# A change to a kernel

A Trainium2 kernel in raw Bass. Each change is traced through the code before it is run; then its result is given, and at the end why.

## The inputs

From the reference program:

~~~python
D_MODEL = 1024
BATCH = 1
SEQ = 512
DEPTH = 1
DEC_BATCH = 8
DEC_SEQ = 8
PAST_LEN = 1024
PAGE_SIZE = 128
POOL_WIDTH = D_MODEL // 2
POOL_WINDOWS = (2, 4, 8, 16)
POOL_GROUPS = len(POOL_WINDOWS)
POOL_GROUP_WIDTH = POOL_WIDTH // POOL_GROUPS
POOL_STATE = max(POOL_WINDOWS) - 1
HEAD_DIM = 64
N_HEADS = (D_MODEL - POOL_WIDTH) // HEAD_DIM
N_KV = 2
REP = N_HEADS // N_KV
NSA_WIDTH = N_HEADS * HEAD_DIM
KV_WIDTH = N_KV * HEAD_DIM
L_CMP = 32
STRIDE = 16
L_SEL = 64
TOP_N = 16
WINDOW = 512
N_BUCKETS = 32
MAX_DIST = 128
D_FF = ((8 * D_MODEL // 3 + 127) // 128) * 128
IN_WIDTH = POOL_WIDTH + NSA_WIDTH + 6 * KV_WIDTH + 3 * N_HEADS
ALPHA = (2.0 * DEPTH) ** 0.25
BETA = (8.0 * DEPTH) ** -0.25
Q_BLOCK = 64
LN_EPS = 1e-5
NEG = -1e30
kernel_name = "hymba_pool_nsa_macaron_decode_step"
~~~

The reference program's inputs, by name, type and shape:

~~~text
x_prompt: float32 [1, 512, 1024]
x_sample: float32 [8, 8, 1024]
c_prompt: float32 [1, 1024]
c_sample: float32 [8, 1024]
cache_k_cmp: float32 [1, 80, 128, 2, 64]
cache_v_cmp: float32 [1, 80, 128, 2, 64]
cache_k_slc: float32 [1, 80, 128, 2, 64]
cache_v_slc: float32 [1, 80, 128, 2, 64]
page_table: int32 [8, 8]
state_k_win: float32 [1, 8, 512, 2, 64]
state_v_win: float32 [1, 8, 512, 2, 64]
state_pool: float32 [1, 8, 15, 512]
w_ada: float32 [1, 1024, 9216]
b_ada: float32 [1, 9216]
ln_gain: float32 [1, 3, 1024]
ln_bias: float32 [1, 3, 1024]
w_ffn1_in: float32 [1, 1024, 5632]
w_ffn1_out: float32 [1, 2816, 1024]
w_ffn2_in: float32 [1, 1024, 5632]
w_ffn2_out: float32 [1, 2816, 1024]
w_in: float32 [1, 1024, 1816]
w_phi_k1: float32 [1, 2048, 64]
w_phi_k2: float32 [1, 64, 64]
w_phi_v1: float32 [1, 2048, 64]
w_phi_v2: float32 [1, 64, 64]
cmp_pos: float32 [1, 32, 64]
w_pool: float32 [1, 4, 128, 128]
pool_scale: float32 [1, 512]
w_out: float32 [1, 1024, 1024]
rel_bias: float32 [8, 32]
~~~

## The kernel

This version passes the check below. Parts that the changes do not touch are left out, as marked.

~~~python
from contextlib import ExitStack
import numpy as np
import concourse.bass as bass
from concourse import mybir
F32 = mybir.dt.float32
F32R = mybir.dt.float32r
I32 = mybir.dt.int32
ALU = mybir.AluOpType
ACT = mybir.ActivationFunctionType
AX = mybir.AxisListType
P = 128
D = 1024
KT = D // P
TP = 512
NB = 8
NI = 8
TS = NB * NI
T = TP + TS
HT = T // 2
NC = 1 + NB
FF = 2816
FT = FF // P
NH, NG, REP, DH = 8, 2, 4, 64
PAST, PAGE = 1024, 128
NPG = PAST // PAGE
WIN = 512
LC, STR = 32, 16
CP = (TP - LC) // STR + 1
CS = (PAST - LC) // STR + 1
# ... lines 30 to 42 left out
WCH = KT * P
OUTK = (8, 7, 7)
# ... lines 45 to 47 left out
CH0, SL0 = {}, {}
_c, _s = 0, [0, 0]
for _n, _k, _a, _b in PHASES:
    CH0[_n], SL0[_n] = _c, tuple(_s)
# ... lines 52 to 55 left out
SHIFT = (0, 24, 48)
SCALE = (8, 32, 56)
GATE = (16, 40, 64)
ACOL = 256
ADA_PRE, ADA_IN, ADA_OUT = 8, FT, 36 - 8 - FT
# ... lines 61 to 66 left out
def build(nc, x_prompt, x_sample, c_prompt, c_sample, cache_k_cmp, cache_v_cmp, cache_k_slc, cache_v_slc,
# ... lines 68 to 72 left out
    ds = bass.ds
    with ExitStack() as ctx:
# ... lines 75 to 78 left out
        XT = sb("XT", [P, KT, T])
        RAW = sb("RAW", [P, 2, WCH])
        WH = sb("WH", [P, 2, WCH], F32R)
        WL = sb("WL", [P, 2, WCH], F32R)
        AW = sb("AW", [P, 2, WCH])
        ADA = sb("ADA", [P, 72, NC])
        PV = sb("PV", [P, PV_N])
        CT = sb("CT", [P, KT, 32])
        SEL = sb("SEL", [P, NC])
# ... lines 88 to 90 left out
        IX = sb("IX", [1, NB * NPG], I32)
        T2 = sb("T2", [P, 2, T])
        RSUM = sb("RSUM", [P, P])
        COV = sb("COV", [P, NBLK])
        JV = sb("JV", [P, NBLK - 3])
# ... lines 96 to 101 stand in the diff
        HH = sb("HH", [P, FT, T], F32R, over)
        HL = sb("HL", [P, FT, T], F32R, over)
        over.close()
        AR2N, AR1N = 2 * KT * T, 2 * FT * T
        AR2 = sb("AR2", [P, AR2N])
        AR1 = sb("AR1", [P, AR1N])
        def carve(ar, size, sizes):
            at, out = 0, {}
            for name, n in sizes:
                out[name] = ar[:, at:at + n]
                at += n
# ... lines 113 to 121 stand in the diff
        BTD = nc.dram_tensor("bt_dram", [NH, BTW], F32, kind="Internal").ap()
        BWD = nc.dram_tensor("bw_dram", [NH, BWW], F32, kind="Internal").ap()
        raw_full = [sem("raw_full0"), sem("raw_full1")]
        hi_done = sem("hi_done")
        split_done = sem("split_done")
        chunk_mm = sem("chunk_mm")
        slot_free = [sem("slot_free0"), sem("slot_free1")]
        ada_full = [sem("ada_full0"), sem("ada_full1")]
        apre_full = [sem(f"apre_full{n}") for n in range(ADA_PRE)]
        ada_mm = sem("ada_mm")
        ada_s = sem("ada_s")
        ada_sum = sem("ada_sum")
# ... lines 134 to 145 left out
        x_t = sem("x_t")
# ... lines 147 to 162 left out
        u_split = sem("u_split")
# ... lines 164 to 173 left out
        def load_chunk(sp, n, slot, parts):
            sp.wait_ge(split_done, n + 1)
            for dst, src in parts:
                sp.dma_start(dst, src).then_inc(raw_full[slot], 16)
# ... lines 178 to 180 left out
        for ph, k, _a2, _b2 in PHASES:
            if k:
                RF0[ph] = tuple(tot)
                for j in range(k):
                    tot[(CH0[ph] + j) % 2] += 16 * DMAS[ph]
        def landed(ph, slot, k):
            return RF0[ph][slot] + 16 * DMAS[ph] * (k + 1)
        def hi(act, n, slot, full):
            act.wait_ge(raw_full[slot], full)
            act.wait_ge(chunk_mm, n + 1)
            nc.scalar.activation(WH[:, slot, :], RAW[:, slot, :], ACT.Copy).then_inc(hi_done, 1)
        def lo(dve, n, slot):
# ... lines 193 to 206 stand in the diff
                                                  R[:, k, h * HT:(h + 1) * HT], start=(k == 0 and q == 0),
# ... lines 208 to 213 stand in the diff
                if made is not None:
                    pe.wait_ge(u_split, made + k + 1)
                for q, (W, R) in enumerate(((WH, RH), (WH, RL), (WL, RH))):
                    for h in range(2):
                        mm = nc.tensor.matmul(ps[:, 2 * uslot + h, 0:HT], W[:, wslot, k * P:(k + 1) * P],
                                              R[:, k0 + k, h * HT:(h + 1) * HT],
                                              start=(first and k == 0 and q == 0),
                                              stop=(last and k == nk - 1 and q == 2))
            mm.then_inc(chunk_mm, 1)
        def next_chunk(ph, j):
# ... lines 224 to 229 left out
        def split_args(ph, j, it=None, per=0):
            n = CH0[ph] + j
            slot = n % 2
            k = (j - (slot - CH0[ph]) % 2) // 2
            full = landed(ph, slot, k)
            if it is not None:
                n = n + it * per
                full = full + it * (16 * DMAS[ph] * (per // 2))
            return n, slot, full
        AFTER = ("ffn1_in", "w_in", "ffn2_in")
        UCNT = (0, 1, 3)
        def mod_dve(m, i):
            buf = T2[:, m % 2, :]
            if m >= 2:
                nc.vector.wait_ge(u_split, KT * UCNT[i] + m - 1)
# ... lines 245 to 248 left out
            sc = ADA[:, SCALE[i] + m, 1:NC].unsqueeze(2).to_broadcast([P, NB, NI])
# ... lines 250 to 252 left out
            nc.vector.tensor_tensor(us, us, sh, ALU.add).then_inc(u32_ready, 1)
        def mod_lo(dve, m, i):
            dve.wait_ge(uh_done, KT * UCNT[i] + m + 1)
            nc.vector.tensor_tensor(UL[:, m, :], T2[:, m % 2, :], UH[:, m, :].bitcast(F32),
                                    ALU.subtract).then_inc(u_split, 1)
        def mod_hi(act, m, i):
            act.wait_ge(u32_ready, KT * i + m + 1)
            nc.scalar.activation(UH[:, m, :], T2[:, m % 2, :], ACT.Copy).then_inc(uh_done, 1)
        SQ = AR2[:, 0:KT * T].rearrange("p (m t) -> p m t", m=KT)
        def ln_pe(pe, i):
            s0, s1 = SL0[f"ln{i}"]
            pe.wait_ge(sum_ready, i + 1)
            pe.wait_ge(slot_free[0], s0 + 1)
# ... lines 266 to 268 left out
            pe.wait_ge(slot_free[1], s1 + 1)
# ... lines 270 to 275 left out
        def add_squares(dve, i, m):
            dve.wait_ge(sq_ready, KT * i + m + 2)
            nc.vector.tensor_tensor(SQ[:, m, :], SQ[:, m, :], SQ[:, m + 1, :], ALU.add).then_inc(sq_added, 1)
        def ln_dve(dve, i, mod):
            dve.wait_ge(stat_mm, i + 1)
            nc.vector.tensor_scalar(tok2(MU[:, :]), psv(0), 1.0 / D, None, ALU.mult).then_inc(slot_free[0], 1)
            nc.vector.drain()
            for m in range(KT):
                nc.vector.tensor_tensor(XT[:, m, :], XT[:, m, :], MU[:, :], ALU.subtract).then_inc(centered, 1)
# ... lines 285 to 292 left out
            r.then_inc(slot_free[1], 1)
            nc.vector.drain()
            for m in range(KT + 1):
                if m < KT:
                    nc.vector.tensor_tensor(XT[:, m, :], XT[:, m, :], RS[:, :], ALU.mult).then_inc(normed, 1)
                if mod is not None and m >= 1:
                    mod_lo(dve, m - 1, mod)
        def ln_act(act, i, mod):
            for m in range(KT):
                act.wait_ge(centered, KT * i + m + 1)
                nc.scalar.activation(SQ[:, m, :], XT[:, m, :], ACT.Square).then_inc(sq_ready, 1)
# ... lines 304 to 309 left out
            for m in range(KT):
# ... lines 311 to 316 left out
                if m >= 2:
                    act.wait_ge(u_split, KT * UCNT[mod] + m - 1)
# ... lines 319 to 323 left out
                nc.scalar.activation(UH[:, m, TP:T], T2[:, m % 2, TP:T], ACT.Copy).then_inc(uh_done, 1)
        def ln_pool(pool, i, mod):
            for m in range(KT):
                pool.wait_ge(normed, KT * i + m + 1)
                if m >= 2:
                    pool.wait_ge(u_split, KT * UCNT[mod] + m - 1)
                xs = XT[:, m, TP:T].rearrange("p (b t) -> p b t", b=NB)
                us = T2[:, m % 2, TP:T].rearrange("p (b t) -> p b t", b=NB)
                sc = ADA[:, SCALE[mod] + m, 1:NC].unsqueeze(2).to_broadcast([P, NB, NI])
# ... lines 333 to 335 left out
                nc.gpsimd.tensor_tensor(us, us, sh, ALU.add).then_inc(us_ready, 1)
                pool.wait_ge(xn_read, KT * i + m + 1)
                nc.gpsimd.tensor_scalar(XT[:, m, :], XT[:, m, :], PV[:, PV_G + 8 * i + m:PV_G + 8 * i + m + 1],
                                        PV[:, PV_B + 8 * i + m:PV_B + 8 * i + m + 1], ALU.mult, ALU.add).then_inc(ln_out, 1)
        def residual(dve, m, s, gate, count):
# ... lines 341 to 347 left out
            nc.vector.tensor_tensor(buf[:, TP:T].rearrange("p (b t) -> p b t", b=NB),
                                    ps[:, 2 * s + 1, TP - HT:HT].rearrange("p (b t) -> p b t", b=NB),
                                    g[:, 0, 1:NC].unsqueeze(2).to_broadcast([P, NB, NI]),
                                    ALU.mult).then_inc(slot_free[s], 1)
            nc.vector.drain()
            nc.vector.scalar_tensor_tensor(out=XT[:, ds(m, 1), :], in0=XT[:, ds(m, 1), :], scalar=ALPHA,
                                           in1=buf.unsqueeze(1), op0=ALU.mult, op1=ALU.add)
            nc.vector.drain()
            nc.vector.tensor_tensor(RS[:, :].unsqueeze(1), RS[:, :].unsqueeze(1), XT[:, ds(m, 1), :], ALU.add)
        def ffn_pe(pe, i):
            a, b = f"ffn{i}_in", f"ffn{i}_out"
            def in_body(it, first):
                for j in range(4):
                    s = j % 2
# ... lines 362 to 369 stand in the diff
                            ada_part(pe, n, j // 2, 0)
                            ada_part(pe, n, j // 2, 1)
                            ada_add(pe, n - 1, 1 - j // 2, 4, it * (4 * NC) + (j // 2) * 2 * NC)
            in_body(0, True)
            with pe.Fori(1, FT // 2) as it:
                in_body(it, False)
            if i == 1:
                ada_add(pe, ADA_PRE + ADA_IN - 1, 1, 4, 2 * ADA_IN * NC)
            pe.wait_ge(hl_done, FT * i + 1)
            def out_body(it, ada):
                for s in range(2):
                    pe.wait_ge(slot_free[s], SL0[b][s] + 1 + it)
                    k0 = 0
# ... lines 383 to 397 left out
        def ffn_act(act, i):
# ... lines 399 to 404 left out
            for j in range(4):
                q = 4 * (FT // 2 - 1) + j
                ph, k = next_chunk(a, q)
# ... lines 408 to 418 left out
        def in_act(act, i, a, it, j, nxt):
# ... lines 420 to 424 left out
            if j % 2 == 0:
                act.wait_ge(chunk_mm, CH0[a] + it * 4 + (j + 3))
                nc.scalar.activation(tok2(MU[:, :]), psv(0), ACT.Silu).then_inc(slot_free[0], 1)
            else:
                act.wait_ge(slot_free[1], SL0[a][1] + 2 + it * 2 + j // 2)
                nc.scalar.activation(HH[:, ds(f, 1), :], T2[:, 0, :].unsqueeze(1), ACT.Copy).then_inc(hh_done, 1)
            if i == 1 and j == 3:
                ada_copy(act, it * 2 + (ADA_PRE + 1), 1, 1)
        def in_dve(dve, i, a, it, j, nxt):
# ... lines 434 to 436 left out
            if j % 2 == 1:
                dve.wait_ge(slot_free[0], SL0[a][0] + 2 + it * 2 + j // 2)
                dve.wait_ge(chunk_mm, CH0[a] + it * 4 + (j + 3))
                dve.wait_ge(hl_done, FT * (i - 1) + 1 + f)
                nc.vector.tensor_tensor(tok2(T2[:, 0, :]), tok2(MU[:, :]), psv(1), ALU.mult).then_inc(slot_free[1], 1)
                dve.wait_ge(hh_done, FT * (i - 1) + 1 + f)
                nc.vector.tensor_tensor(HL[:, ds(f, 1), :], T2[:, 0, :].unsqueeze(1),
                                        HH[:, ds(f, 1), :].bitcast(F32), ALU.subtract).then_inc(hl_done, 1)
        def ffn_dve(dve, i):
# ... lines 446 to 461 left out
            def out_body(it, nxts):
                for s in range(2):
                    for c in range(3):
                        nx = nxts(3 * s + c)
                        if nx:
                            lo(dve, nx[0], nx[1])
                    residual(dve, it * 2 + s, s, 0 if i == 1 else 2, CH0[b] + it * 6 + (3 * s + 2 + 3))
                nc.vector.drain()
            with dve.Fori(0, KT // 2 - 1) as it:
                out_body(it, lambda j: split_args(b, j + 1, it, 6))
            out_body(KT // 2 - 1, lambda j: (lambda q: split_args(*q) if q else None)(
                next_chunk(b, 6 * (KT // 2 - 1) + j)))
            nc.vector.drain()
# ... lines 475 to 490 stand in the diff
            def out_body(it, ada):
                for j in range(6):
                    slot = (CH0[b] + j) % 2
                    c = j % 3
                    k0, nk = sum(OUTK[:c]), OUTK[c]
                    load_chunk(sp, CH0[b] + it * 6 + j, slot,
                               [(RAW[:, slot, 0:nk * P].rearrange("p (k n) -> p k n", k=nk),
                                 w2v[:, k0:k0 + nk, ds((it * 2 + j // 3) * P, P)])])
                    if ada and j % 3 == 1:
                        ada_load(sp, it * 2 + (j // 3 + ADA_PRE + ADA_IN), 0)
# ... lines 501 to 506 left out
        wav = w_ada[0].rearrange("(k p) n -> p k n", p=P)
        def ada_load(sp, n, half):
            sp.wait_ge(ada_mm, n * 2 + (half + 1))
            sp.dma_start(AW[:, half, :].rearrange("p (k n) -> p k n", k=4),
                         wav[:, 4 * half:4 * half + 4, ds(n * ACOL, ACOL)]).then_inc(ada_full[half], 16)
        def ada_part(pe, n, odd, half, pre=None):
            if half == 0:
                pe.wait_ge(ada_s, n + 1)
            if pre is None:
                pe.wait_ge(ada_full[half], (n - ADA_PRE) * 16 + 16)
                src = AW[:, half, :]
            else:
                pe.wait_ge(apre_full[n], 16)
                src = pre[:, half * 4 * ACOL:(half + 1) * 4 * ACOL]
            for k in range(4):
                mm = nc.tensor.matmul(ps[32 * k:32 * k + 32, 6 + odd, 0:ACOL], CT[:, 4 * half + k, :],
# ... lines 523 to 538 stand in the diff
                                    PV[:, dst:dst + n].unsqueeze(2).to_broadcast([P, n, NC]), ALU.add)
            nc.vector.drain()
        def ada_fold(i):
            g = PV[:, PV_G + 8 * (i - 1):PV_G + 8 * i].unsqueeze(2).to_broadcast([P, KT, NC])
            b = PV[:, PV_B + 8 * (i - 1):PV_B + 8 * i].unsqueeze(2).to_broadcast([P, KT, NC])
            sc, sh = (ADA[:, q[i]:q[i] + KT, :] for q in (SCALE, SHIFT))
            tmp = MU[:, 0:KT * NC].rearrange("p (t c) -> p t c", c=NC)
            nc.vector.tensor_tensor(tmp, sc, b, ALU.mult)
            nc.vector.drain()
            nc.vector.tensor_tensor(sh, sh, tmp, ALU.add)
            nc.vector.tensor_tensor(sc, sc, g, ALU.mult)
            nc.vector.drain()
        def ada_evac_in(dve):
            dve.wait_ge(ada_sum, 2 + ADA_PRE + 1 + ADA_IN)
# ... lines 553 to 557 left out
        def ada_evac_out(dve):
            dve.wait_ge(ada_sum, 2 + ADA_PRE + 1 + ADA_IN + ADA_OUT)
# ... lines 560 to 569 left out
        QT = v1["QT"].rearrange("p (m t) -> p m t", m=15)
        NAT = v1["NAT"].rearrange("p (t n) -> p t n", t=5)
        NATP = v1["PX"][:, 0:1024].rearrange("p (t n) -> p t n", t=2)
        MKC, MVC, MKS, MVS, MKW, MVW, MG = 8, 9, 10, 11, 12, 13, 14
# ... lines 574 to 577 left out
        def win_parts(slot, c0, c1):
            wv = w_in[0].rearrange("(k p) n -> p k n", p=P)
            dst = RAW[:, slot, :].rearrange("p (k n) -> p k n", k=KT)
            return [(dst[:, :, 0:64], wv[:, :, c0]), (dst[:, :, 64:128], wv[:, :, c1])]
        NATG = []
# ... lines 583 to 587 left out
        def attn_sp(sp):
            a = "w_in"
            n0 = CH0[a]
            def columns(it, at, j, c0, c1, b):
                load_chunk(sp, it * 2 + (n0 + at + j), (n0 + j) % 2, win_parts((n0 + j) % 2, ds(c0, 64), ds(c1, 64)))
                if b is not None:
                    sp.wait_ge(chunk_mm, 2 + CH0["w_in"])
# ... lines 595 to 597 left out
            for kv, w1 in enumerate((w_phi_k1, w_phi_v1)):
                sp.dma_start(WPHI[:, kv], w1[0].rearrange("(l p) h -> p l h", p=P)).then_inc(phi_full, 16)
# ... lines 600 to 614 left out
            slot = n0 % 2
            dst = RAW[:, slot, :].rearrange("p (k n) -> p k n", k=KT)
# ... lines 617 to 620 left out
            def out_load(q, j):
                slot = (n0 + j) % 2
                cols = ds((q + j) * P, P)
                dst = RAW[:, slot, :].rearrange("p (k n) -> p k n", k=KT)
# ... lines 625 to 631 left out
            sp.dma_start(POSN[0:LP, :], cmp_pos[0].rearrange("(l q) d -> l (q d)", q=2)).then_inc(pos_in, 16)
            sp.dma_start(SPN[0:NB * PST, :], state_pool[0].rearrange("b t n -> (b t) n")).then_inc(spn_in, 16)
            sp.wait_ge(phi_zero, 1)
            for W2, src in ((W2K, w_phi_k2), (W2V, w_phi_v2)):
                for g in range(2):
                    sp.dma_start(W2[64 * g:64 * g + 64, 64 * g:64 * g + 64], src[0]).then_inc(phi2_full, 16)
# ... lines 638 to 641 left out
            for h in (0, 4):
                sp.dma_start(GS[:, h:h + 4, :], bass.AP(BTD.tensor, 1 + h * BTW, [[1, P], [BTW, 4], [1, 512]])).then_inc(gs_in, 16)
            sp.wait_ge(conv_done, 2)
            for b in range(2):
                sp.dma_start(AWF[64 * b:64 * b + 64, 0:PAST + NI],
                             bass.AP(BTD.tensor, EOFF - 7, [[BTW, NH], [1, NI], [1, PAST + NI]])).then_inc(sb_in, 16)
                sp.dma_start(AWF[64 * b:64 * b + 64, 1032:1032 + WIN + NI],
                             bass.AP(BWD.tensor, EOFF - 7, [[BWW, NH], [1, NI], [1, WIN + NI]])).then_inc(sb_in, 16)
            sp.wait_ge(kv_out, 16 * KV_STORES)
            sp.wait_ge(rev_done, 2)
            for c, src in enumerate((s_vs[0], s_vw[0, :, WIN - NI:WIN])):
                sp.dma_start(VNW[0:NI, :, c, :], src.rearrange("b i g d -> i b (g d)")).then_inc(vnw_in, 16)
            sp.wait_ge(gd_out, 48)
            with nc.allow_non_contiguous_dma(reason="a few gates"):
                for b in range(2):
                    for c in range(3):
                        sp.dma_start(GR[64 * b:64 * b + 64, :, c:c + 1],
                                     bass.AP(GD.tensor, c * NB * 64 + b * 64, [[1, 64], [128, 4], [1, 1]])).then_inc(gr_in, 16)
            sp.wait_ge(vc_ready, 1)
            with sp.Fori(0, 4) as it:
                sp.wait_ge(sk_t, it * 6 + 6)
                for b in range(2):
# ... lines 664 to 666 left out
                    sp.dma_start(KWN[:, b], state_k_win[0, ds(it * 2 + b, 1)].rearrange("a (j p) g d -> p (a j) (g d)", p=P)).then_inc(kwn_full, 16)
# ... lines 668 to 670 left out
        def attn_pool(pool):
            pool.wait_ge(ix_in, 16)
            pool.wait_ge(chunk_mm, 2 + CH0["w_in"])
# ... lines 674 to 684 left out
            for c in range(3):
                pool.dma_start(GD[c].rearrange("b h i -> h b i"),
                               QT[NH * c:NH * c + NH, MG, TP:T].rearrange("h (b i) -> h b i", b=NB)).then_inc(gd_out, 16)
# ... lines 688 to 692 left out
            for k, (dp, dsm) in enumerate(((p_kc, s_kc), (p_vc, s_vc), (p_ks, s_ks), (p_vs, s_vs), (p_kw, s_kw), (p_vw, s_vw))):
# ... lines 694 to 699 left out
                pool.dma_start(row.rearrange("b t g d -> b t (g d)"), NAT[0:TS, 4, c:c + P]).then_inc(kv_out, 16)
            for dst, src in ((s_kw, state_k_win), (s_vw, state_v_win)):
                pool.dma_start(dst[0, :, 0:WIN - NI].rearrange("b t g d -> b (t g d)").rearrange("b (x y) -> b x y", y=1024),
                               src[0, :, NI:WIN].rearrange("b t g d -> b (t g d)").rearrange("b (x y) -> b x y", y=1024)).then_inc(kv_out, 16)
# ... lines 704 to 707 left out
            pool.dma_start(s_pool[0, :, PST - NI:PST], NATP[0:TS, 1, :]).then_inc(natp_out, 16)
# ... lines 709 to 717 left out
            for g, w in enumerate(POOLW):
# ... lines 719 to 738 left out
                nc.gpsimd.tensor_tensor(us, ns_[:, :, PST:23], us, ALU.subtract).then_inc(pooled, 1)
            with pool.Fori(0, REP) as it:
                for g in range(NG):
# ... lines 742 to 745 left out
                    nc.gpsimd.tensor_tensor(o, o, TMPO[g][:, 1], ALU.add).then_inc(added[g], 1)
# ... lines 747 to 750 left out
            with pool.Fori(0, 4) as it:
# ... lines 752 to 755 left out
                nc.gpsimd.tensor_copy(KTW[:, :, WIN:WIN + NI],
                                      QT[:, MKW, ds(it * 16 + TP, 16)].rearrange("p (b i) -> p b i", b=2)).then_inc(sq_copy, 1)
                pool.wait_ge(sav_done, it + 1)
                for b in range(2):
                    pool.dma_start(VWN[:, b], state_v_win[0, ds(it * 2 + b, 1)].rearrange("a (j p) g d -> p (a j) (g d)", p=P)).then_inc(vwn_full, 16)
# ... lines 761 to 770 left out
        def nat_pe(pe, k0, k1):
            for k in range(k0, k1):
                t, tiles, dst = NATG[k]
# ... lines 774 to 779 left out
        def nat_act(act, k0, k1):
            for k in range(k0, k1, 2):
                t, tiles, dst = NATG[k]
# ... lines 783 to 785 left out
        def nat_dve(dve, k0, k1):
            for k in range(k0 + 1, k1, 2):
                t, tiles, dst = NATG[k]
# ... lines 789 to 791 left out
        def attn_pe(pe):
# ... lines 793 to 913 left out
            def turn_keys(it):
                pe.wait_ge(ksn_full, it * 256 + 256)
                pe.wait_ge(kwn_full, it * 32 + 32)
                for k in range(6):
                    pe.wait_ge(sk_a, it * 6 + (k + 1))
                    for j in range(4):
                        src = KSN[:, k // 2, 4 * (k % 2) + j, :] if k < 4 else KWN[:, k - 4, j, :]
                        mm = nc.tensor.transpose(ps[:, 4 + k % 2, j * P:(j + 1) * P], src, IDN[:, :])
                    mm.then_inc(sk_t, 1)
            def pair_pe(it, last):
# ... lines 924 to 942 left out
                nc.tensor.matmul(ps[:, 6, 128:128 + NBLK], SPC[0:CS, :], COV[0:CS, :], start=True, stop=True).then_inc(im1, 1)
                pe.wait_ge(im_ready, it + 1)
                nc.tensor.matmul(ps[:, 6, 160:160 + NBLK], RSUM[:, :], IM[:, :], start=True, stop=True).then_inc(im2, 1)
                for k, (eng_sem, cnt, cols) in enumerate(((sp_win, 1, [XW0 + j * P for j in range(4)]),
# ... lines 947 to 991 left out
            with pe.Fori(0, 4) as it:
                for j in range(2):
                    pe.wait_ge(slot_free[j], SL0[a][j] + 1 + it)
                    product(pe, it * 2 + (CH0[a] + j), (CH0[a] + j) % 2, j, 0, KT, UH, UL, True, True,
                            made=2 * KT if j == 0 else None)
        def attn_act(act):
            a = "w_in"
            def evac(m, s, scale, n):
                act.wait_ge(chunk_mm, n + 3)
                dst = QT[:, ds(m, 1), :].rearrange("p a (h t) -> p (a h) t", h=2)
                nc.scalar.activation(dst, psv(s), ACT.Copy, scale=scale).then_inc(slot_free[s], 1)
# ... lines 1003 to 1006 left out
            for m0, its, scale in ((4, 2, QSC), (8, 3, 1.0)):
                with act.Fori(0, its) as it:
                    for j in range(2):
                        n, slot, full = split_args(a, m0 + j + 1, it, 2)
# ... lines 1011 to 1013 left out
            act.wait_ge(chunk_mm, CH0[a] + 14 + 3)
            nc.scalar.activation(tok2(QT[0:24, MG, :]), ps[0:24, 0:2, 0:HT], ACT.Sigmoid).then_inc(slot_free[0], 1)
# ... lines 1016 to 1020 left out
            nc.scalar.activation(GN.rearrange("p c h t -> p (c h) t"),
                                 ps[:, 4, 0:P].rearrange("p (t n) -> p n t", t=4)[:, 0:24, :], ACT.Copy).then_inc(gn_ready, 1)
            act.wait_ge(spn_t, 1)
            nc.scalar.activation(EXS.rearrange("p g b t -> p (g b t)"), ps[:, 6, 0:480], ACT.Copy).then_inc(exs_ready, 1)
# ... lines 1025 to 1029 left out
            nc.scalar.activation(G[:, 0:4, :], GS[:, 0:4, ::-1], ACT.Copy).then_inc(rev_done, 1)
# ... lines 1031 to 1044 left out
            nc.scalar.activation(WBI[:, :], AWF[:, 1032:1032 + WIN + NI][:, ::-1], ACT.Copy).then_inc(rev_done, 1)
# ... lines 1046 to 1048 left out
            nc.scalar.activation(PTC[:, 0:4, :].rearrange("p h n -> p (h n)"), ps[:, 2, :], ACT.Copy).then_inc(cpt_a, 1)
            with act.Fori(0, REP) as it:
                for i in range(16):
# ... lines 1052 to 1056 left out
                    if i % 2 == 1:
                        k = i - 1
                        nk = (item(k)[1] + 1) * P
                        act.wait_ge(t_done, it * 16 + (k + 5))
                        act.wait_ge(av_done, it * 16 + (k + 1))
                        nc.scalar.activation(PT[:, 0, 0:nk], ps[:, 4, 0:nk], ACT.Copy).then_inc(pt_a, 1)
            for r in range(2):
                act.wait_ge(o_t, r + 1)
                nc.scalar.activation(QT[:, 4 + r, 0:TP], ps[:, r, :], ACT.Copy).then_inc(o_a, 1)
# ... lines 1066 to 1070 left out
            def keys(it):
                act.wait_ge(ss_mm, it + 1)
                for k in range(6):
                    act.wait_ge(sk_t, it * 6 + (k + 7))
                    dst = KTS[:, k // 2, 512 * (k % 2):512 * (k % 2) + 512] if k < 4 else KTW[:, k - 4, 0:512]
                    nc.scalar.activation(dst, ps[:, 4 + k % 2, :], ACT.Copy).then_inc(sk_a, 1)
            def pair_act(it, load, last):
# ... lines 1078 to 1082 left out
                nc.scalar.activation(SPC[0:CS, :], ps[0:CS, 6, 0:P], ACT.Copy).then_inc(spc_ev, 1)
# ... lines 1084 to 1087 left out
                nc.scalar.activation(SPT[:, 0:512], ps[:, 4, :], ACT.Copy).then_inc(sp_a, 1)
# ... lines 1089 to 1094 left out
                nc.scalar.activation(SPT[:, 1024:1536], ps[:, 4, :], ACT.Copy).then_inc(sp_a, 1)
# ... lines 1096 to 1113 left out
            for m in range(KT):
                nc.scalar.activation(UH[:, m, :], QT[:, m, :], ACT.Copy).then_inc(uh_done, 1)
            for j in range(8):
                hi(act, *split_args(*next_chunk("w_out", j)))
        def attn_dve(dve):
            a = "w_in"
            for j in range(1, 15):
                n, slot, _f = split_args(*next_chunk(a, j))
# ... lines 1122 to 1152 left out
            nc.vector.tensor_reduce(SUMC[:, :, :], PCX[:, :, :, :], AX.X, ALU.add)
# ... lines 1154 to 1156 left out
                                           op0=ALU.is_lt, op1=ALU.mult).then_inc(cp_ready, 1)
            nc.vector.drain()
            nc.vector.tensor_tensor(WC[:, :, :], WC[:, :, :], GN[:, 0], ALU.mult)
            dve.wait_ge(cpt, 2)
# ... lines 1161 to 1167 stand in the diff
                nc.vector.tensor_tensor(ONAT[:, t, :].rearrange("p (r g n) -> p r g n", r=REP, g=NG),
                                        ps[:, 4 + t, :].rearrange("p (r g n) -> p r g n", r=REP, g=NG),
                                        WC[:, :, t].rearrange("p (g r) -> p r g", g=NG).unsqueeze(3).to_broadcast([P, REP, NG, DH]),
                                        ALU.mult).then_inc(on_init, 1)
            nc.vector.drain()
            with dve.Fori(0, REP) as it:
# ... lines 1174 to 1182 left out
                def evac(i):
                    nk = (item(i)[1] + 1) * P
                    dve.wait_ge(t_done, it * 16 + (i + 5))
                    dve.wait_ge(av_done, it * 16 + (i + 1))
                    nc.vector.tensor_copy(PT[:, 1, 0:nk], ps[:, 5, 0:nk]).then_inc(pt_d, 1)
# ... lines 1188 to 1191 left out
                nc.vector.tensor_copy(QS.unsqueeze(1), QT[:, ds(it + 5, 1), 0:TP]).then_inc(qs_ready, 1)
                evac(15)
                for g in range(NG):
                    dve.wait_ge(av_done, it * 16 + (17 + g))
                nc.vector.reciprocal(MU[:, 32:48], MU[:, 16:32])
                nc.vector.drain()
                for g in range(NG):
# ... lines 1199 to 1204 stand in the diff
                                            WGT[:, g].unsqueeze(3).to_broadcast([P, 2, 4, DH]), ALU.mult).then_inc(comb[g], 1)
            for r in range(2, 4):
                dve.wait_ge(o_t, r + 1)
                nc.vector.tensor_copy(QT[:, 4 + r, 0:TP], ps[:, r, :]).then_inc(o_d, 1)
# ... lines 1209 to 1212 left out
            nc.vector.memset(SX[:, XC0 + CS:XC0 + P], 0.0)
            dve.wait_ge(gr_in, 96)
            nc.vector.drain()
            with dve.Fori(0, 4) as it:
# ... lines 1217 to 1219 left out
                nc.vector.tensor_reduce(NMC, SX[:, XC0:XC0 + CS], AX.X, ALU.min).then_inc(scx, 1)
# ... lines 1221 to 1271 left out
                nc.vector.tensor_tensor(OW[:, 0:DH], OW[:, 0:DH], SO[:, 2], ALU.add).then_inc(ow_ready, 1)
                nc.vector.drain()
            for m in range(KT):
                dve.wait_ge(uh_done, KT * 2 + m + 1)
                nc.vector.tensor_tensor(UL[:, m, :], QT[:, m, :], UH[:, m, :].bitcast(F32), ALU.subtract).then_inc(u_split, 1)
            nc.vector.memset(RS[:, :], 0.0)
            nc.vector.drain()
            dve.wait_ge(ln_out, KT)
            for j in range(8):
                n, slot, _f = split_args(*next_chunk("w_out", j))
                lo(dve, n, slot)
                residual(dve, j, j % 2, 1, CH0["w_out"] + j + 3)
            nc.vector.drain()
# ... lines 1285 to 1291 stand in the diff
        oPM = 15 * T + NB * PAST - 4 * LP * 32
        PM = AR1[:, oPM:oPM + 4 * LP * 32].rearrange("p (v g l n) -> p v g l n", v=2, g=NG, l=LP)
        v3 = carve(AR2, AR2N, [("SBI", PAST + NI), ("WBI", WIN + NI), ("KSN", 2 * PAST), ("KWN", 2 * WIN), ("VWN", 2 * WIN),
                               ("KTS", 2 * (PAST + NI)), ("KTW", 2 * (WIN + NI))])
        SBI, WBI = v3["SBI"], v3["WBI"]
        KSN = v3["KSN"].rearrange("p (b j n) -> p b j n", b=2, j=NPG)
        KWN = v3["KWN"].rearrange("p (b j n) -> p b j n", b=2, j=4)
        VWN = v3["VWN"].rearrange("p (b j n) -> p b j n", b=2, j=4)
        KTS = v3["KTS"].rearrange("p (b t) -> p b t", b=2)
        KTW = v3["KTW"].rearrange("p (b t) -> p b t", b=2)
# ... lines 1302 to 1353 left out
        pooled = sem("pooled")
# ... lines 1355 to 1423 left out
                mm.then_inc(kt_t, 1)
        def conv_pe(pe, kv):
            pe.wait_ge(kt_a, 8 * kv + 10)
            pe.wait_ge(kt_d, 8 * kv + 10)
# ... lines 1428 to 1434 stand in the diff
                for q in range(2):
                    src = QT[64 * g:64 * g + 64, MKC + kv, :]
                    src = bass.AP(src.tensor, src.offset + q, [list(src.ap[0]), [2, LP], [STR, CP]])
                    dst = PM[64 * q:64 * q + 64, kv, g, :, 0:CP]
                    if kv:
                        nc.scalar.activation(dst, src, ACT.Copy)
                    else:
                        nc.vector.tensor_copy(dst, src)
            for g in range(NG):
                if kv:
                    nc.scalar.activation(PM[:, kv, g, :, CP], ps[:, 5, 0:LP], ACT.Copy).then_inc(pm_ready, 1)
                else:
                    nc.vector.tensor_copy(PM[:, kv, g, :, CP], ps[:, 5, 0:LP]).then_inc(pm_ready, 1)
        def compress_evac(eng, kv, q):
            for b in range(NB):
                eng.wait_ge(kt_t, 8 * kv + b + 1)
# ... lines 1451 to 1457 stand in the diff
                        ev = nc.vector.tensor_copy(dst, src)
                ev.then_inc((kt_a, kt_d)[q], 1)
        def key_page(eng, it, b, j):
            page = eng.value_load(IX[0:1, ds(it * 16 + (b * NPG + j), 1)], min_val=0, max_val=79)
            eng.dma_start(KSN[:, b, j, :], cache_k_slc[0, ds(page, 1)].rearrange("a p g d -> (a p) (g d)")).then_inc(ksn_full, 16)
# ... lines 1463 to 1478 left out
        def _(sp):
            sp.dma_start(CN[0:1, :], c_prompt).then_inc(c_in, 16)
            sp.dma_start(CN[1:NC, :], c_sample).then_inc(c_in, 16)
            for at, src in ((PV_BADA, b_ada[0].rearrange("(t p) -> t p", p=P)),
                            (PV_G, ln_gain[0].rearrange("s (t p) -> (s t) p", p=P)),
                            (PV_B, ln_bias[0].rearrange("s (t p) -> (s t) p", p=P)),
                            (PV_PS, pool_scale[0].rearrange("(t p) -> t p", p=P))):
                sp.dma_start(PVN[at:at + src.shape[0], :], src).then_inc(vec_in, 16)
            for t in range(4):
                sp.dma_start(XN[:, t, :], x_prompt[0, t * P:(t + 1) * P, :]).then_inc(x_in, 16)
# ... lines 1489 to 1497 stand in the diff
            for t in range(5):
                sp.wait_ge(y_a, t + 1)
                sp.wait_ge(y_d, t + 1)
                dst = y_p[0, t * P:(t + 1) * P, :] if t < 4 else y_s.rearrange("b t n -> (b t) n")
                sp.dma_start(dst, YN[0:P if t < 4 else TS, t, :]).then_inc(y_out, 16)
# ... lines 1503 to 1558 left out
        def _(act):
            act.sem_inc(kt_a, 2)
            act.sem_inc(ada_s, 2)
            act.sem_inc(sk_a, 2)
            act.sem_inc(so_a, 1)
            act.wait_ge(c_in, 32)
            nc.scalar.activation(CSL[0:NC, :], CN[0:NC, :], ACT.Silu).then_inc(c_silu, 1)
            act.wait_ge(c_t, 1)
# ... lines 1567 to 1583 stand in the diff
            ln_act(act, 0, 1)
            attn_act(act)
            ln_act(act, 1, 2)
            ffn_act(act, 2)
            ln_act(act, 2, None)
            for t in range(5):
                n = P if t < 4 else TS
                act.wait_ge(y_t, t + 1)
                nc.scalar.activation(YN[0:n, t, 0:512], ps[0:n, 2 * t % 8, :], ACT.Copy).then_inc(y_a, 1)
        @block.tensor
        def _(pe):
            pe.sem_inc(chunk_mm, 2)
            pe.sem_inc(ada_mm, 2)
            pe.sem_inc(ada_sum, 2)
# ... lines 1598 to 1611 left out
            for f in range(KT):
                s = f % 2
                pe.wait_ge(slot_free[s], f // 2 + 1)
                for t in range(4):
                    nc.tensor.transpose(ps[:, 2 * s, t * P:(t + 1) * P], XN[:, t, f * P:(f + 1) * P], IDN[:, :])
                nc.tensor.transpose(ps[:, 2 * s + 1, 0:TS], XN[0:TS, 4, f * P:(f + 1) * P],
# ... lines 1618 to 1629 stand in the diff
            ln_pe(pe, 1)
            ffn_pe(pe, 2)
            ln_pe(pe, 2)
            for s in range(2):
                pe.wait_ge(slot_free[s], SL0["y"][s] + 1)
            def y_tile(t, m):
                n = P if t < 4 else TS
                return nc.tensor.transpose(ps[0:n, 2 * t % 8 + m // 4, (m % 4) * P:(m % 4 + 1) * P],
                                           XT[:, m, t * P:t * P + n], IDN[:, :])
# ... lines 1639 to 1651 left out
        def _(dve):
# ... lines 1653 to 1657 left out
            dve.sem_inc(comb[1], 1)
            dve.sem_inc(sx_slc, 1)
            dve.sem_inc(so_comb, 1)
            dve.sem_inc(slot_free[0], 1)
            dve.sem_inc(slot_free[1], 1)
# ... lines 1663 to 1681 stand in the diff
            ln_dve(dve, 1, 2)
            ffn_dve(dve, 2)
            ln_dve(dve, 2, None)
            for t in range(5):
                n = P if t < 4 else TS
                dve.wait_ge(y_t, t + 1)
                nc.vector.tensor_copy(YN[0:n, t, 512:D], ps[0:n, 2 * t % 8 + 1, :]).then_inc(y_d, 1)
_INS = ['x_prompt', 'x_sample', 'c_prompt', 'c_sample', 'cache_k_cmp', 'cache_v_cmp', 'cache_k_slc', 'cache_v_slc',
        'page_table', 'state_k_win', 'state_v_win', 'state_pool', 'w_ada', 'b_ada', 'ln_gain', 'ln_bias',
        'w_ffn1_in', 'w_ffn1_out', 'w_ffn2_in', 'w_ffn2_out', 'w_in', 'w_phi_k1', 'w_phi_k2', 'w_phi_v1', 'w_phi_v2',
# ... lines 1692 to 1712 left out
~~~

## The check

Each version is built for the chip and then run in the instruction-level simulator with its race detector on. The run must end, and the outputs must be finite and agree with the reference within bounds. A version can fail by a data race, a semaphore race, a deadlock, NaN or inf, wrong values, a read of memory that it has not written, or a refusal by the build. The simulator fills memory that was never written with NaN and refuses most reads of bytes that still belong to an earlier tile. The race detector takes semaphore waits and drains, with what follows from them, as order. Queue order serves between TensorE's matmuls and transposes, except in the row-tile case below; on another engine it does not order a compute instruction's write after an earlier compute instruction's read, whatever the distance. It also counts as data races, when nothing orders them, two engines on one PSUM bank and 32-partition quadrant, reads included; two matmuls from different row tiles of one tiling mode into one bank and quadrant; and two Pool instructions in which different Q7 cores both read or both write the same 16 partitions, the cores being counted from each operand's start partition. A wait on an engine's compute instruction covers its earlier compute instructions. Most reads of SBUF or PSUM bytes last written under another tensor's name are refused, padding included.

## Change 1, to the kernel above

~~~diff
--- before.py
+++ after.py
@@ -96,6 +96,7 @@
         RCN = sb("RCN", [P, PST])
         MU = sb("MU", [P, T])
         RS = sb("RS", [P, T])
+        ADS = RS[:, 0:2 * ACOL]
         over = ExitStack()
         UH = sb("UH", [P, KT, T], F32R, over)
         UL = sb("UL", [P, KT, T], F32R, over)
@@ -113,9 +114,10 @@
             assert at <= size, (at, size)
             return out
         v0 = carve(AR1, AR1N, [("XN", 5 * D), ("CN", D), ("CSL", D), ("PVN", P), ("TAB", NBKT), ("BT", BTW), ("BW", BWW),
-                               ("AP", ADA_PRE * 1024)])
-        AP1, AP2 = (v.rearrange("p (s n) -> p s n", n=KT * ACOL) for v in (v0["AP"], AR2[:, 0:ADA_PRE * 1024]))
-        APRE = [(AP1, AP2)[n % 2][:, n // 2, :] for n in range(ADA_PRE)]
+                               ("AP", (ADA_PRE - 1) * KT * ACOL)])
+        AP = v0["AP"].rearrange("p (s n) -> p s n", n=KT * ACOL)
+        APRE = [AP[:, n, :] for n in range(ADA_PRE - 1)] + [AW[:, :, :].rearrange("p s n -> p (s n)")]
+        PRE = [c for q in range(ADA_PRE // 2) for c in (q, q + ADA_PRE // 2)]
         XN = v0["XN"].rearrange("p (t n) -> p t n", t=5)
         CN, CSL, PVN, TAB, BT, BW = (v0[k] for k in ("CN", "CSL", "PVN", "TAB", "BT", "BW"))
         ps = ctx.enter_context(nc.psum_tensor("ps", [P, 8, 512], F32))
@@ -193,14 +195,16 @@
             dve.wait_ge(hi_done, n + 1)
             nc.vector.tensor_tensor(WL[:, slot, :], RAW[:, slot, :], WH[:, slot, :].bitcast(F32),
                                     ALU.subtract).then_inc(split_done, 1)
-        def first_pair(pe, ph, made):
+        def first_begin(pe, ph):
             pe.wait_ge(split_done, CH0[ph] + 1 + 3)
             for s in range(2):
                 pe.wait_ge(slot_free[s], SL0[ph][s] + 1)
-            for k in range(KT):
-                pe.wait_ge(u_split, made + k + 1)
-                for s in range(2):
-                    w = (CH0[ph] + s) % 2
+        def first_step(pe, ph, made, k0, nk):
+            for s in range(2):
+                w = (CH0[ph] + s) % 2
+                for k in range(k0, k0 + nk):
+                    if s == 0:
+                        pe.wait_ge(u_split, made + k + 1)
                     for q, (W, R) in enumerate(((WH, UH), (WH, UL), (WL, UH))):
                         for h in range(2):
                             mm = nc.tensor.matmul(ps[:, 2 * s + h, 0:HT], W[:, w, k * P:(k + 1) * P],
@@ -208,6 +212,11 @@
                                                   stop=(k == KT - 1 and q == 2))
                     if k == KT - 1:
                         mm.then_inc(chunk_mm, 1)
+        def first_pair(pe, ph, made):
+            first_begin(pe, ph)
+            for k in range(KT - 2):
+                first_step(pe, ph, made, k, 1)
+            first_step(pe, ph, made, KT - 2, 2)
         def product(pe, n, wslot, uslot, k0, nk, RH, RL, first, last, made=None):
             pe.wait_ge(split_done, n + 3)
             for k in range(nk):
@@ -362,8 +371,8 @@
                     if not first or j > 1:
                         pe.wait_ge(slot_free[s], SL0[a][s] + 1 + it * 2 + j // 2)
                         product(pe, CH0[a] + it * 4 + j, (CH0[a] + j) % 2, s, 0, KT, UH, UL, True, True)
-                    elif j == 0:
-                        first_pair(pe, a, KT * (0 if i == 1 else 3))
+                    elif j == 0 and i == 2:
+                        first_pair(pe, a, KT * 3)
                     if i == 1:
                         n = it * 2 + (j // 2 + ADA_PRE)
                         if j % 2 == 1:
@@ -475,16 +484,26 @@
             dve.sem_inc(sum_ready, 1)
             if i == 1:
                 ada_evac_out(dve)
+        def ffn_in_load(sp, i, it, j, w1):
+            a = f"ffn{i}_in"
+            slot = (CH0[a] + j) % 2
+            col = (it * 2 + j // 2) * P + (j % 2) * FF
+            load_chunk(sp, CH0[a] + it * 4 + j, slot,
+                       [(RAW[:, slot, :].rearrange("p (k n) -> p k n", k=KT),
+                         w1[0].rearrange("(k p) n -> p k n", p=P)[:, :, ds(col, P)])])
         def ffn_sp(sp, i, w1, w2):
             a, b = f"ffn{i}_in", f"ffn{i}_out"
-            w1v = w1[0].rearrange("(k p) n -> p k n", p=P)
             w2v = w2[0].rearrange("(k p) n -> p k n", p=P)
-            with sp.Fori(0, FT // 2) as it:
+            if i == 1:
                 for j in range(4):
-                    slot = (CH0[a] + j) % 2
-                    col = (it * 2 + j // 2) * P + (j % 2) * FF
-                    load_chunk(sp, CH0[a] + it * 4 + j, slot,
-                               [(RAW[:, slot, :].rearrange("p (k n) -> p k n", k=KT), w1v[:, :, ds(col, P)])])
+                    if j >= 2:
+                        ffn_in_load(sp, 1, 0, j, w1)
+                    if j % 2 == 1:
+                        ada_load(sp, j // 2 + ADA_PRE, 0)
+                        ada_load(sp, j // 2 + ADA_PRE, 1)
+            with sp.Fori(1 if i == 1 else 0, FT // 2) as it:
+                for j in range(4):
+                    ffn_in_load(sp, i, it, j, w1)
                     if i == 1 and j % 2 == 1:
                         ada_load(sp, it * 2 + (j // 2 + ADA_PRE), 0)
                         ada_load(sp, it * 2 + (j // 2 + ADA_PRE), 1)
@@ -523,16 +542,16 @@
                                       src[:, k * ACOL:(k + 1) * ACOL], start=(half == 0), stop=(half == 1),
                                       tile_position=(0, 32 * k))
             mm.then_inc(ada_mm, 1)
-        def ada_add(pe, n, odd, bank, col):
+        def ada_add(pe, n, odd, bank, col, src=T2[:, 1, 0:2 * ACOL]):
             pe.wait_ge(ada_s, n + 3)
             for c in range(2):
-                mm = nc.tensor.matmul(ps[:, bank, ds(col + c * NC, NC)], T2[:, 1, odd * ACOL + c * P:odd * ACOL + (c + 1) * P],
+                mm = nc.tensor.matmul(ps[:, bank, ds(col + c * NC, NC)], src[:, odd * ACOL + c * P:odd * ACOL + (c + 1) * P],
                                       SEL[:, :], start=True, stop=True)
             mm.then_inc(ada_sum, 1)
-        def ada_copy(act, n, odd, late):
+        def ada_copy(act, n, odd, late, dst=T2[:, 1, 0:2 * ACOL]):
             act.wait_ge(ada_mm, n * 2 + 4)
             act.wait_ge(ada_sum, n + 1 + late)
-            nc.scalar.activation(T2[:, 1, odd * ACOL:(odd + 1) * ACOL], ps[:, 6 + odd, 0:ACOL], ACT.Copy).then_inc(ada_s, 1)
+            nc.scalar.activation(dst[:, odd * ACOL:(odd + 1) * ACOL], ps[:, 6 + odd, 0:ACOL], ACT.Copy).then_inc(ada_s, 1)
         def ada_evac(dst, bank, c0, n):
             nc.vector.tensor_tensor(ADA[:, dst:dst + n, :],
                                     ps[:, bank, c0:c0 + n * NC].rearrange("p (t c) -> p t c", c=NC),
@@ -1161,7 +1180,6 @@
             nc.vector.tensor_copy(PTC[:, 4:8, :].rearrange("p h n -> p (h n)"), ps[:, 3, :]).then_inc(cpt_d, 1)
             nc.vector.drain()
             nc.vector.tensor_copy(QS, QT[:, 4, 0:TP]).then_inc(qs_ready, 1)
-            dve.wait_ge(pooled, 4)
             for t in range(4):
                 if t == 0:
                     dve.wait_ge(ocm, 1)
@@ -1199,6 +1217,7 @@
                     nc.vector.tensor_tensor(WGT[:, g], WGT[:, g], GN[:, 1:3, ds(it + 4 * g, 1), :].rearrange("p c a t -> p c (a t)"),
                                             ALU.mult)
                 nc.vector.drain()
+                dve.wait_ge(pooled, 4)
                 for g in range(NG):
                     dve.wait_ge(added[g], it + 1)
                     nc.vector.tensor_tensor(TMPO[g], ps[:, 6 + g, :].rearrange("p (c t n) -> p c t n", c=2, t=4),
@@ -1285,7 +1304,7 @@
             dve.sem_inc(sum_ready, 1)
         v2 = carve(AR2, AR2N, [("KT8", NB * PAST), ("W2K", P), ("W2V", P), ("POSN", P), ("HG", 536)])
         LP = LC // 2
-        KT8 = v2["KT8"].rearrange("p (g b t) -> p g b t", g=NG, b=NB)
+        KT8 = v2["KT8"].rearrange("p (g b l j) -> p g b l j", g=NG, b=NB, l=8)
         W2K, W2V, POSN, HG = (v2[k] for k in ("W2K", "W2V", "POSN", "HG"))
         WPHI = AW[:, :, :].rearrange("p v (l n) -> p v l n", l=LP)
         PG = AR1[:, 15 * T:15 * T + 2 * NB * PAST].rearrange("p (s j n) -> p s j n", s=2 * NB, j=NPG // 2)
@@ -1428,7 +1447,7 @@
             for l in range(LP):
                 for g in range(NG):
                     mm = nc.tensor.matmul(ps[64 * g:64 * g + 64, 4 + kv, 0:NB * CS], WPHI[:, kv, l, :],
-                                          KT8[:, g, :, l:l + 8 * (CS - 1) + 1:8], start=(l == 0), stop=(l == LP - 1))
+                                          KT8[:, g, :, l % 8, l // 8:l // 8 + CS], start=(l == 0), stop=(l == LP - 1))
             mm.then_inc(conv_done, 1)
         def prompt_blocks(eng, kv):
             for g in range(NG):
@@ -1451,7 +1470,8 @@
                 if kv:
                     eng.wait_ge(conv_done, 1)
                 for g in range(NG):
-                    dst, src = KT8[64 * q:64 * q + 64, g, b, :], ps[64 * g:64 * g + 64, 2 * (b % 2) + q, :]
+                    dst = KT8[64 * q:64 * q + 64, g, b]
+                    src = ps[64 * g:64 * g + 64, 2 * (b % 2) + q, :].rearrange("p (j l) -> p l j", l=8)
                     if q == 0:
                         ev = nc.scalar.activation(dst, src, ACT.Copy)
                     else:
@@ -1489,9 +1509,12 @@
             sp.dma_start(XN[0:TS, 4, :], x_sample.rearrange("b t n -> (b t) n")).then_inc(x_in, 16)
             sp.dma_start(TAB[0:NH, :], rel_bias).then_inc(tab_in, 16)
             sp.dma_start(IX[:, :], page_table.rearrange("(a b) n -> a (b n)", a=1)).then_inc(ix_in, 16)
-            for n in range(ADA_PRE):
+            for n, c in enumerate(PRE):
                 sp.dma_start(APRE[n].rearrange("p (k n) -> p k n", k=KT),
-                             wav[:, :, n * ACOL:(n + 1) * ACOL]).then_inc(apre_full[n], 16)
+                             wav[:, :, c * ACOL:(c + 1) * ACOL]).then_inc(apre_full[n], 16)
+                if n == 1:
+                    for j in range(2):
+                        ffn_in_load(sp, 1, 0, j, w_ffn1_in)
             ffn_sp(sp, 1, w_ffn1_in, w_ffn1_out)
             attn_sp(sp)
             ffn_sp(sp, 2, w_ffn2_in, w_ffn2_out)
@@ -1567,17 +1590,20 @@
             act.wait_ge(consts, 1)
             nc.scalar.activation(CT[:, :, 0:NC], ps[:, 6, 0:KT * NC].rearrange("p (k c) -> p k c", c=NC),
                                  ACT.Copy).then_inc(ct_ready, 1)
-            for f in range(KT):
-                s = f % 2
+            for f in range(0, KT, 2):
                 act.wait_ge(x_t, f + 1)
-                nc.scalar.activation(XT[:, f, 0:TP], ps[:, 2 * s, :], ACT.Copy)
-                nc.scalar.activation(XT[:, f, TP:T], ps[:, 2 * s + 1, 0:TS], ACT.Copy).then_inc(slot_free[s], 1)
-            with act.Fori(0, ADA_PRE // 2) as it:
+                nc.scalar.activation(XT[:, f, 0:TP], ps[:, 0, :], ACT.Copy)
+                nc.scalar.activation(XT[:, f, TP:T], ps[:, 1, 0:TS], ACT.Copy).then_inc(slot_free[0], 1)
+            for q in range(ADA_PRE // 2):
                 for n in range(2):
-                    ada_copy(act, it * 2 + n, n, 0)
-            for j in range(2):
-                hi(act, *split_args("ffn1_in", j))
-            for m in range(KT):
+                    ada_copy(act, 2 * q + n, n, 0, ADS)
+                if q == 0:
+                    for j in range(2):
+                        hi(act, *split_args("ffn1_in", j))
+                else:
+                    for m in (2 * q - 2, 2 * q - 1):
+                        mod_hi(act, m, 0)
+            for m in (KT - 2, KT - 1):
                 mod_hi(act, m, 0)
             act.wait_ge(bt_out, 32)
             ffn_act(act, 1)
@@ -1618,12 +1644,19 @@
                                     IDN[0:TS, 0:TS]).then_inc(x_t, 1)
             pe.wait_ge(ct_ready, 1)
             pe.wait_ge(consts, 2)
-            for n in range(ADA_PRE):
-                for j in range(2):
-                    ada_part(pe, n, n % 2, j, APRE[n])
-                if n:
-                    ada_add(pe, n - 1, (n - 1) % 2, 5, (n - 1) * 2 * NC)
-            ada_add(pe, ADA_PRE - 1, 1, 5, (ADA_PRE - 1) * 2 * NC)
+            def ada_pair(q):
+                for n in (2 * q, 2 * q + 1):
+                    for j in range(2):
+                        ada_part(pe, n, n % 2, j, APRE[n])
+                for n in (2 * q, 2 * q + 1):
+                    ada_add(pe, n, n % 2, 5, n * 2 * NC, ADS)
+            ada_pair(0)
+            ada_pair(1)
+            first_begin(pe, "ffn1_in")
+            for q in range(ADA_PRE // 2):
+                first_step(pe, "ffn1_in", 0, 2 * q, 2)
+                if q + 2 < ADA_PRE // 2:
+                    ada_pair(q + 2)
             ffn_pe(pe, 1)
             ln_pe(pe, 0)
             attn_pe(pe)
@@ -1663,19 +1696,27 @@
             dve.wait_ge(pv_t, 1)
             nc.vector.tensor_copy(PV[:, :], ps[:, 4, 0:PV_N])
             nc.vector.drain()
-            dve.wait_ge(ada_sum, 2 + ADA_PRE)
-            ada_evac(0, 5, 0, 2 * ADA_PRE)
-            nc.vector.tensor_scalar(ADA[:, 8:16, :], ADA[:, 8:16, :], 1.0, None, ALU.add)
-            nc.vector.drain()
+            for f in range(1, KT, 2):
+                dve.wait_ge(x_t, f + 1)
+                nc.vector.tensor_copy(XT[:, f, 0:TP], ps[:, 2, :])
+                nc.vector.tensor_copy(XT[:, f, TP:T], ps[:, 3, 0:TS]).then_inc(slot_free[1], 1)
             dve.wait_ge(slot_free[0], 5)
-            dve.wait_ge(slot_free[1], 5)
-            for j in range(2):
-                lo(dve, *split_args("ffn1_in", j)[:2])
-            for m in range(KT + 1):
-                if m < KT:
+            nc.vector.drain()
+            for q in range(ADA_PRE // 2):
+                dve.wait_ge(ada_sum, 2 + 2 * q + 2)
+                c = 4 * q * NC
+                ada_evac(SHIFT[0] + 2 * q, 5, c, 2)
+                ada_evac(SCALE[0] + 2 * q, 5, c + 2 * NC, 2)
+                sc = ADA[:, SCALE[0] + 2 * q:SCALE[0] + 2 * q + 2, :]
+                nc.vector.tensor_scalar(sc, sc, 1.0, None, ALU.add)
+                nc.vector.drain()
+                if q == 0:
+                    for j in range(2):
+                        lo(dve, *split_args("ffn1_in", j)[:2])
+                for m in (2 * q, 2 * q + 1):
                     mod_dve(m, 0)
-                if m >= 1:
-                    mod_lo(dve, m - 1, 0)
+                for m in (2 * q, 2 * q + 1):
+                    mod_lo(dve, m, 0)
             ffn_dve(dve, 1)
             ln_dve(dve, 0, 1)
             attn_dve(dve)
~~~

### Trace

1. Hunks in order.
 - ADS names RS[:, 0:512].
 - AP in AR1 grows to 7 x 2048 columns; the AR2 half goes; the eighth preload sits in AW; PRE = 0,4,1,5,2,6,3,7.
 - first_pair splits into first_begin and first_step (banks 0-3, split_done, slot_free, u_split, chunk_mm).
 - in_body calls first_pair only for i == 2.
 - ffn_sp takes its first trip out of the loop; ffn_in_load is new.
 - ada_add and ada_copy take a source or destination.
 - wait_ge(pooled, 4) moves into the REP loop.
 - KT8 is stored (l, j); conv_pe and compress_evac follow.
 - SP interleaves two weight chunks with the preloads.
 - ACT keeps even XT tiles; DVE takes odd ones (banks 2, 3).
 - PE runs ada_pair(q) between first_steps.
 - DVE evacuates ADA from bank 5 in four portions.

2. ADS in RS. ada_copy writes RS[:, 0:512] by halves and ada_add reads them. Copy n waits "act.wait_ge(ada_sum, n + 1 + late)" with late 0. ada_sum starts at 2, so copy 2 needs 3, meaning add 0 is done, and copy 3 needs 4. Add n waits ada_s n + 3, which is copy n. DVE reaches ffn_dve only past ada_sum 10, after add 7. No printed RS use falls earlier.

3. Preload buffers. APRE[7] is AW as 2048 columns; half 1 of ada_part reads columns 1024-2047, AW[:, 1, :]. ada_load(8, 0) waits ada_mm 17; the start value is 2, and part 7 half 0 makes 17. ada_load(8, 1) waits 18. Both overwrites follow their reads. In AR1, XN + CN + CSL + PVN + TAB + AP is 5120 + 1024 + 1024 + 128 + NBKT + 14336 of 25344 columns; BTW, BWW and NBKT are in lines left out, so the exact total cannot be formed.

4. Order of ADA columns. Position n holds chunk PRE[n], 256 columns, so two 128-row tiles. Pair q holds chunks q and q + 4, which are tiles 2q, 2q+1 (shift) and 8+2q, 9+2q (scale). Adds put position n at bank 5 column 18n; the evac reads c = 36q for shift and c + 18 for scale. The layout agrees.

5. Does PE, ACT, DVE and SP progress close a cycle? PE issues ada_pair(0) and ada_pair(1), then first_begin waits split_done 4. ACT does copies 0, 1, the two hi, copies 2, 3, mod_hi 0, 1. DVE evacuates portion 0, does lo 0, 1, mod_dve 0, 1, and mod_lo 0, 1 after uh_done 2. That gives u_split 2, so first_step(0) runs, then ada_pair(2). Copies 4, 5 follow, then mod_hi 2, 3; DVE's portion 1 needs ada_sum 6, already met. Portion 3 needs 10, reached after first_step(1) and ada_pair(3). SP's two chunk loads wait split_done 1 and 2, which the passing code met before any lo. No cycle appears.

6. Bank 5: is each DVE read kept apart from the PE's next writes? The writer is "nc.tensor.matmul(ps[:, bank, ds(col + c * NC, NC)], ..." with bank 5. The reader is ada_evac, "ps[:, bank, c0:c0 + n * NC]", also bank 5, all 128 partitions.
 - q = 0: DVE passes "dve.wait_ge(ada_sum, 2 + 2 * q + 2)" at 4, after adds 0 and 1, and reads columns 0-35.
 - PE proceeds at once to ada_pair(1). Parts 2 and 3 wait ada_s 3 and 4 plus apre_full; adds 2 and 3 wait ada_s 5 and 6, then write columns 36-71 of bank 5.

7. Is there an indirect order from DVE's portion 0 to add 2? ada_s 5 comes from ACT's copy 2, which waits ada_mm 8 and ada_sum 3. In front of copy 2 ACT runs hi 0 and hi 1, waiting raw_full and chunk_mm 1 and 2; the former comes from SP and the latter starts at 2. SP's loads for these two wait split_done 1 and 2, not a new lo: first_begin's demand of 4 for two lo shows the start value is 2. The DVE lo calls stand behind portion 0, but nothing before add 2 waits for them. The slot_free[1] increments from DVE precede portion 0. No edge leads from the read to the write.

8. The same at a later trip. first_step(0) waits u_split 1 and 2, so portion 0 is done before ada_pair(2). Portion 1 follows mod_lo 1 on DVE, waits ada_sum 6 and reads columns 36-71, while adds 4 and 5 write columns 72-107 of bank 5 with waits on ada_s only. ada_s 7 comes from copy 4, whose ACT predecessors mod_hi 0 and 1 need only u32_ready of portion 0. Portion 1 against adds 4, 5 is unordered; portion 2 against adds 6, 7 likewise. The last, portion 3, has no later bank 5 add in the printed lines.

9. Do disjoint columns excuse this? The Trainium skill on PSUM says that engines collide on one bank and 32-partition quadrant whatever the address, disjoint columns included. The check counts this as a data race. Before the change one evac waited for all eight adds, so the pair did not exist. Finding: a bank conflict, without any closing wait.

10. Odd XT copies. PE transposes f odd into banks 2, 3 after slot_free[1] f//2 + 1; DVE copies after x_t f + 1 and increments. "dve.wait_ge(slot_free[0], 5)" covers ACT's even tiles and the drain covers DVE's own. These close.

11. T2 in the first in_body: ada_add(7, odd 1, bank 4) reads T2[:, 1, 256:512], not chunk 7 but mod data of m = 7. It goes to column 0, one extra add that "2 + ADA_PRE + 1 + ADA_IN" counts. PE has passed u_split 8 by then, so those bytes are written and stable. Copy 8 writes columns 0-255 after ada_mm 20, later than u_split 8.

12. KT8: old token l + 8c; new index (l % 8, l // 8 + c) means 8(l // 8 + c) + l % 8, the same. l // 8 + CS is at most 64, inside j. compress_evac's "p (j l) -> p l j" matches. Other uses of KT8 are not printed.

13. pooled: the wait leaves the ONAT initialisation at t = 0..3 without it. Whether ONAT or WC shares bytes with the pool inputs is in lines left out, so nothing rests on it. The new place, repeated inside the loop at 4, is met on each trip.

14. Weighing: the run should progress and the arithmetic matches. The bank 5 pairing of DVE's portion 0 with add 2, and the next two like it, have no order on any schedule, so the race detector is expected to report it first. The ONAT overlap is only possible and comes later. The forecast is a data race by PSUM bank conflict.

Verdict before the run: it fails with a data race (chance of passing: 10 in 100).

### Result

The version failed with a data race.

~~~text
PsumBankConflict: PSUM bank conflict (core 0): PE WRITE(ps) and the earlier DVE READ(ps) both use PSUM bank 5, partitions 0-31, and nothing orders them: the earlier instruction is DVE instruction #11 and engine PE is only synchronized with DVE instructions through #7.
Prior Instruction I-7709 : DVE TensorTensor out=[dt.float32@ADA_set+72:[[648, 128], [1, 18]]] in=[dt.float32@ps_set+2578:[[4096, 128], [1, 18]], dt.float32@PV_set+8:[[124, 128], [1, 2], [0, 9]]] op=AluOpType.add 
Current Instruction I-4227 :  PE Matmult wait:S[ada_s]>=5 out=[dt.float32@ps_set+2596:[[4096, 128], [1, 9]]] in=[dt.float32@SEL_set:[[9, 128], [1, 9]], dt.float32@RS_set:[[576, 128], [1, 128]]] start_tensor_calc=True stop_tensor_calc=True tile_size=(128, 128) tile_position=(0, 0) 
~~~

## Trying a fix

Steps 6 and 7 found this. The DVE read at ps+2578 is bank 5 column 18, portion 0's scale evac; the PE write at ps+2596, ada_s>=5, is add 2 at column 36. PE is synchronized with DVE only through #7; the read is #11. Step 8's later pairs share the fault.

~~~diff
--- before.py
+++ after.py
@@ -1650,5 +1650,5 @@
                         ada_part(pe, n, n % 2, j, APRE[n])
                 for n in (2 * q, 2 * q + 1):
-                    ada_add(pe, n, n % 2, 5, n * 2 * NC, ADS)
+                    ada_add(pe, n, n % 2, 5 - q % 2, n * 2 * NC, ADS)
             ada_pair(0)
             ada_pair(1)
@@ -1706,6 +1706,6 @@
                 dve.wait_ge(ada_sum, 2 + 2 * q + 2)
                 c = 4 * q * NC
-                ada_evac(SHIFT[0] + 2 * q, 5, c, 2)
-                ada_evac(SCALE[0] + 2 * q, 5, c + 2 * NC, 2)
+                ada_evac(SHIFT[0] + 2 * q, 5 - q % 2, c, 2)
+                ada_evac(SCALE[0] + 2 * q, 5 - q % 2, c + 2 * NC, 2)
                 sc = ADA[:, SCALE[0] + 2 * q:SCALE[0] + 2 * q + 2, :]
                 nc.vector.tensor_scalar(sc, sc, 1.0, None, ALU.add)
~~~

Pairs alternate between banks 5 and 4. Pair 2 follows first_step(0), whose u_split 2 comes after portion 0; pair 3 follows u_split 4, after portion 1. The extra bank 4 add follows u_split 8, after portion 3. The PV copy from bank 4 precedes the odd XT copies that slot_free[1] covers. No wait is added, so no new cycle. The moved pooled wait and left-out aliases remain the main risk. Chance of passing: 72 in 100.

The patched version passed the check.

The run confirms that alternating banks 5 and 4 clears the reported pair and shows no second fault; the patched version was not run on a chip. The patch cures the fault: it adds no wait and gives up neither the overlap nor any part of the change. Add and evacuation have to change together, because each evacuation must read the bank that its adds wrote. That bank 4 is otherwise free this early rests partly on left-out lines.

## Why change 1 failed

The rule is the Trainium skill's PSUM page and the stated check: two engines on one bank and 32-partition quadrant conflict when nothing orders their accesses, disjoint columns included. Before the change, one evacuation waited `2 + ADA_PRE`, all eight adds, so no add into bank 5 could meet it.

The skill page reports PSUM_COLLISION and wrong read data when such accesses overlap on trn2, so a chip would be exposed too (not run).

The trace in hindsight. Steps 6 and 7 decided it and hold: no edge leads through copy 2 to the add.

Step 8's further pairs, portion 1 with adds 4 and 5 and portion 2 with adds 6 and 7, recount correctly; no run reported them, and the alternation separates them.

Step 5's chunk counts assume CH0 of `ffn1_in` is 0, in left-out lines. Step 8's "no later bank 5 add" also rests on such lines, as do the space total in step 3, KT8's other uses in step 12 and ONAT in step 13.

The patched version keeps the moved `pooled` wait, so step 13's doubt is settled for this check.

To carry over. When one evacuation of a PSUM bank is split into portions that overlap later matmuls into the same bank, look for an order, direct or through other engines, from each read to the next write of that bank and quadrant. Disjoint columns do not replace it; another bank for the next portion does, if the reuse of each bank is ordered after its last read.
